# A change to a kernel

A Trainium2 kernel in raw Bass. Each change is traced through the code before it is run; then its result is given, and at the end why.

## The inputs

From the reference program:

~~~python
D_MODEL = 1024
BATCH = 1
SEQ = 256
DEPTH = 1
DEC_BATCH = 1
DEC_SEQ = 1024
PAST_LEN = 256
GRID_W = 64
N_DIR = 2
HG_WIDTH = 512
HG_HEADS = 4
HG_DK = 128
HG_DV = HG_WIDTH // HG_HEADS
HG_CHUNK = 16
LRU_WIDTH = 512
LRU_BLOCKS = 8
LRU_BLOCK = LRU_WIDTH // LRU_BLOCKS
LRU_C = 8.0
CONV_W = 4
CONV_LEFT = 2
D_FF = 4 * D_MODEL
EPS = 1e-6
POS_BASE = 10000.0
HG_QF = N_DIR * HG_HEADS * HG_DK
SPLITS = (HG_QF, 2 * HG_QF, 2 * HG_QF + HG_WIDTH, 2 * HG_QF + 2 * HG_WIDTH,
          2 * HG_QF + 2 * HG_WIDTH + LRU_WIDTH)
IN_COLS = 2 * HG_QF + 2 * HG_WIDTH + 2 * LRU_WIDTH
MIX_WIDTH = HG_WIDTH + LRU_WIDTH
kernel_name = "hybrid_hgrn2_rglru_diffusion_step"
_drawn_inputs = setup_inputs
def setup_inputs(seed: int = 0) -> dict:
    key = jax.random.key(seed)
    ks = jax.random.split(key, 26)
    def nrm(k, shape, s):
        return jax.random.normal(k, shape, jnp.float32) * s
    a8 = jax.random.uniform(ks[20], (DEPTH, N_DIR, LRU_WIDTH), jnp.float32, minval=0.9, maxval=0.999)
    a = a8 ** (1.0 / LRU_C)
    lam = jnp.log(a) - jnp.log1p(-a)
    return {
        'x_prompt': nrm(ks[0], (BATCH, SEQ, D_MODEL), 1.0),
        'x_sample': nrm(ks[1], (DEC_BATCH, DEC_SEQ, D_MODEL), 1.0),
        'c': nrm(ks[2], (DEC_BATCH, D_MODEL), 1.0),
        'state_hgrn': nrm(ks[3], (DEC_BATCH, DEPTH, N_DIR, HG_HEADS, HG_DK, HG_DV), 0.3),
        'state_rglru': nrm(ks[4], (DEC_BATCH, DEPTH, N_DIR, LRU_WIDTH), 0.5),
        'c_ctx': nrm(ks[5], (D_MODEL,), 1.0),
        'w_ada': nrm(ks[6], (DEPTH, D_MODEL, 6 * D_MODEL), 0.5 * D_MODEL ** -0.5),
        'b_ada': nrm(ks[7], (DEPTH, 6 * D_MODEL), 0.02),
        'norm1_gain': 1.0 + nrm(ks[8], (DEPTH, D_MODEL), 0.02),
        'norm2_gain': 1.0 + nrm(ks[9], (DEPTH, D_MODEL), 0.02),
        'w_in': nrm(ks[10], (DEPTH, D_MODEL, IN_COLS), D_MODEL ** -0.5),
        'hg_lb_logits': nrm(ks[11], (DEPTH + 1, N_DIR, HG_HEADS, HG_DK), 0.5),
        'hg_norm_gain': 1.0 + nrm(ks[12], (DEPTH, HG_HEADS, HG_DV), 0.02),
        'conv_w': nrm(ks[13], (DEPTH, CONV_W, LRU_WIDTH), CONV_W ** -0.5),
        'conv_b': nrm(ks[14], (DEPTH, LRU_WIDTH), 0.02),
        'lru_wa': nrm(ks[15], (DEPTH, N_DIR, LRU_BLOCKS, LRU_BLOCK, LRU_BLOCK), LRU_BLOCK ** -0.5),
        'lru_ba': nrm(ks[16], (DEPTH, N_DIR, LRU_WIDTH), 0.02),
        'lru_wx': nrm(ks[17], (DEPTH, N_DIR, LRU_BLOCKS, LRU_BLOCK, LRU_BLOCK), LRU_BLOCK ** -0.5),
        'lru_bx': nrm(ks[18], (DEPTH, N_DIR, LRU_WIDTH), 0.02),
        'lru_lambda': lam,
        'w_out': nrm(ks[21], (DEPTH, MIX_WIDTH, D_MODEL), MIX_WIDTH ** -0.5),
        'w_ff1': nrm(ks[22], (DEPTH, D_MODEL, D_FF), D_MODEL ** -0.5),
        'w_ff2': nrm(ks[23], (DEPTH, D_FF, D_MODEL), D_FF ** -0.5),
        'final_gain': 1.0 + nrm(ks[24], (D_MODEL,), 0.02),
    }
def setup_inputs(seed=0):
    import zlib
    import numpy as np
    out = dict(_drawn_inputs(seed))
    spreads = {}
    factors = {'state_hgrn': 64.0,
     'state_rglru': 3.594,
     'norm1_gain': 3.32,
     'norm2_gain': 18.345,
     'hg_norm_gain': 23.437,
     'lru_ba': 21.96,
     'lru_bx': 8.0,
     'final_gain': 24.529}
    for name, (base, spread) in spreads.items():
        noise = np.random.default_rng([zlib.crc32(name.encode()), seed]).standard_normal(out[name].shape)
        drawn = base * np.exp(spread * noise) if base else spread * noise
        out[name] = __import__('jax').numpy.asarray(drawn.astype(out[name].dtype))
    for name, factor in factors.items():
        out[name] = (out[name] * factor).astype(out[name].dtype)
    return out
~~~

## The kernel

This version passes the check below. Parts that the changes do not touch are left out, as marked.

~~~python
import concourse.bass as bass
from concourse import mybir
from contextlib import ExitStack
F32 = mybir.dt.float32
F32R = mybir.dt.float32r
I32 = mybir.dt.int32
ALU = mybir.AluOpType
ACT = mybir.ActivationFunctionType
P = 128
D_MODEL = 1024
CTX, LAT = 256, 1024
TOKENS = CTX + LAT
GRID_W = 64
KT = D_MODEL // P
IN_BLOCKS, FF_BLOCKS, ADA_BLOCKS = 32, 32, 48
HEADS, DIRS = 4, 2
CHUNKS = TOKENS // P
CTX_CHUNKS = CTX // P
EPS = 1e-6
LRU_C = 8.0
CONV_W, CONV_LEFT = 4, 2
TOK_BLOCKS = ((0, 256), (256, 512), (768, 512))
SEGS = ((0, CTX, 0), (CTX, LAT, 1))
GROUPS = ((0, 2), (2, 4), (6, 4))
T_V, T_GATE, T_Q0, T_F0, T_Q1, T_F1, T_LX, T_LG = range(8)
PER_HEAD = 8
VEC = {}
# ... lines 28 to 32 left out
NVEC = _at
LEVELS = 7
MASKED = 5
MASKS = 1 + DIRS * MASKED
POS_COLS = 4 * (LAT // GRID_W) + 4 * GRID_W
KB = 1024
BASE = 16512
AREA = BASE + 3840
class Ctx:
    pass
def ds(at, n=1):
    return bass.ds(at, n)
def peeled(eng, n, body):
    body(0)
    with eng.Fori(1, n) as i:
        body(i)
def first(i):
    return isinstance(i, int) and i == 0
def is_last(h):
    return isinstance(h, int) and h == HEADS - 1
def wait_apart(g, eng, sem, value):
    eng.wait_ge(sem, value)
    eng.wait_ge(g.constants_ready, 1)
def exact_product(nc, out, w_hi, w_lo, x_hi, x_lo, start, stop):
    nc.tensor.matmul(out, w_lo, x_hi, start=start, stop=False)
    nc.tensor.matmul(out, w_hi, x_lo, start=False, stop=False)
    return nc.tensor.matmul(out, w_hi, x_hi, start=False, stop=stop)
FOLD_STEPS = 7
def modulation_by_fold(ops, eng, g, raw, product, acc, i, step, acc_used, done):
    tiles_before, uses_before = i
    count = tiles_before * FOLD_STEPS
    n = 0
    for c, dst in enumerate((product, raw)):
        ops.tensor_tensor(dst.rearrange("p (k n) -> p k n", k=KT), raw.rearrange("p (k n) -> p k n", k=KT),
                          g.cond_s[:, :, c:c + 1].broadcast_to([P, KT, P]), ALU.mult).then_inc(step, 1)
        n += 1
        for half in (4 * P, 2 * P):
            eng.wait_ge(step, count + n)
            ops.tensor_tensor(dst[:, 0:half], dst[:, 0:half], dst[:, half:2 * half], ALU.add).then_inc(step, 1)
            n += 1
        if c == 0 and not first(uses_before):
            eng.wait_ge(acc_used, uses_before)
        eng.wait_ge(step, count + n)
        ops.tensor_tensor(acc[:, c, :], dst[:, 0:P], dst[:, P:2 * P], ALU.add).then_inc(done if c else step, 1)
        n += 1
    assert n == FOLD_STEPS + 1
def modulation_sum(nc, g, acc, column):
    for c in range(2):
        last = nc.tensor.matmul(column(c), acc[:, c, :], g.ones[:, 0:1], start=True, stop=True)
    return last
def at(nc, name, shape, dtype, kb):
    return nc.alloc_sbuf_tensor_at(name, shape, dtype, offset=AREA + int(kb * KB))
def modulation_and_input(nc, g, a):
    ctx = ExitStack()
    with ctx:
        sem = lambda n: ctx.enter_context(nc.semaphore(n))
# ... lines 89 to 95 left out
        product = at(nc, "fold_product", [P, 2, D_MODEL], F32, 191)
        acc = at(nc, "fold_acc", [P, 2, 2, P], F32, 187)
        consts_in, pos_in, cond_in, cond_ready = sem("consts_in"), sem("pos_in"), sem("cond_in"), sem("cond_ready")
        ada_in = [sem(f"ada_in{j}") for j in range(4)]
        ada_used = [sem(f"ada_used{j}") for j in range(4)]
        fold_step, acc_used = [sem(f"fold_step{j}") for j in range(2)], [sem(f"acc_used{j}") for j in range(2)]
        x_in = [sem(f"x_in{s}") for s in range(2)]
        x_used = [sem(f"x_used{s}") for s in range(2)]
        x_moved = [sem(f"x_moved{s}") for s in range(2)]
        squared = [sem(f"squared{s}") for s in range(2)]
        added_up = [sem(f"added_up{s}") for s in range(2)]
        summed = [sem(f"summed{s}") for s in range(2)]
        mod_ready, setup = sem("mod_ready"), sem("setup")
        n_lat = LAT // (2 * P)
        pos_r = pos[:, 0:4 * 16].rearrange("p (f r) -> p f r", f=4)
        pos_c = pos[:, 64:64 + 4 * 64].rearrange("p (f c) -> p f c", f=4)
        x = g.x_first
        block = ctx.enter_context(nc.Block())
        @block.sync
        def _(sp):
            def load_x(i):
                for s in range(2):
                    sp.wait_ge(x_used[s], i + 1)
                    sp.dma_start(x_tok[:, s, :], a["x_sample"][ds((i * 2 + s) * P, P), :]).then_inc(x_in[s], 16)
            def load_ada(i):
                for j in range(4):
                    if not first(i):
                        sp.wait_ge(ada_used[j], i)
                    sp.dma_start(ada_raw[:, j, :], a["w_ada"][ds(i * 4 + j), :, :].rearrange("a p n -> p (a n)")
                                 ).then_inc(ada_in[j], 16)
            sp.dma_start(g.ident[:, :], a["ident"]).then_inc(consts_in, 16)
            sp.dma_start(x_tok[:, 0, :], a["x_prompt"][0:P, :]).then_inc(x_in[0], 16)
            sp.dma_start(x_tok[:, 1, :], a["x_prompt"][P:2 * P, :]).then_inc(x_in[1], 16)
            load_ada(0)
            load_x(0)
            with sp.Fori(1, n_lat) as i:
                load_x(i)
                load_ada(i)
            for s in range(2):
                sp.dma_start(g.in_ring.raw[:, s, :], a["w_in"][s, :, :]).then_inc(g.in_ring.raw_in[s], 16)
        @block.gpsimd
        def _(pool):
            pool.wait_ge(cond_ready, 1)
            def fold(i):
                pool.wait_ge(ada_in[2], i * 16 + 16)
                modulation_by_fold(nc.gpsimd, pool, g, ada_raw[:, 2, :], product[:, 0, :], acc[:, 0, :, :], (i, i),
                                   fold_step[0], acc_used[0], ada_used[2])
            peeled(pool, n_lat, fold)
        @block.scalar
# ... lines 145 to 162 left out
        def _(pe):
            pe.wait_ge(consts_in, 16)
            def turn(i):
                for s in range(2):
                    pe.wait_ge(x_in[s], i * 16 + 16)
                    if not first(i):
                        pe.wait_ge(x_moved[s], i * 2)
                    for f in range(KT):
                        last = nc.tensor.transpose(g.bank[2 * s + f // 4][:, (f % 4) * P:(f % 4 + 1) * P],
                                                   x_tok[:, s, f * P:(f + 1) * P], g.ident[:, :])
                    last.then_inc(x_used[s], 1)
            def sums(i):
                pe.wait_ge(g.constants_ready, 1)
                for s in range(2):
                    pe.wait_ge(added_up[s], i + 1)
                    nc.tensor.matmul(g.bank[5][:, ds(i * 2 + s)], sq_sum[:, s, :], g.ones[:, 0:1],
                                     start=True, stop=True).then_inc(summed[s], 1)
            def modulation(i):
                for j in range(2):
                    pe.wait_ge(ada_in[j], i * 16 + 16)
                    for k in range(KT):
                        last = nc.tensor.matmul(g.bank[4][:, ds((i * 4 + j) * 2, 2)], ada_raw[:, j, k * P:(k + 1) * P],
                                                cond_s[:, k, :], start=(k == 0), stop=(k == KT - 1))
                    last.then_inc(ada_used[j], 1)
            def folded(i):
                for j in range(2):
                    pe.wait_ge(ada_used[2 + j], i + 1)
                    modulation_sum(nc, g, acc[:, j, :, :], lambda c: g.bank[4][:, ds((i * 4 + 2 + j) * 2 + c)]
                                   ).then_inc(acc_used[j], 1)
            turn(0)
            sums(0)
# ... lines 194 to 204 left out
        def _(dve):
# ... lines 206 to 213 left out
            def add_up(i):
                for s in range(2):
                    dve.wait_ge(squared[s], i + 1)
                    if not first(i):
                        dve.wait_ge(summed[s], i)
                    nc.vector.tensor_reduce(sq_sum[:, s, :], sq[:, s, :, :].rearrange("p k t -> p t k"),
                                            axis=mybir.AxisListType.X, op=ALU.add).then_inc(added_up[s], 1)
# ... lines 221 to 242 left out
            for j in range(2):
                dve.wait_ge(ada_used[j], n_lat)
                dve.wait_ge(acc_used[j], n_lat)
            nc.vector.tensor_tensor(g.mod[:, 0:16, :], g.bank[4][:, 0:32].rearrange("p (j c) -> p j c", c=2),
                                    g.v("b_ada", 0, 16).unsqueeze(2).broadcast_to([P, 16, 2]), ALU.add
# ... lines 248 to 255 left out
class Norm:
    PAIRS = KT // 2
    def __init__(self, nc, g, sem, name, x, gain_amp, shift, weights, source=None):
        self.nc, self.g, self.x, self.gain_amp, self.shift, self.weights, self.source = (
            nc, g, x, gain_amp, shift, weights, source)
        self.tmp = at(nc, name + "tmp", [P, 2, TOKENS], F32, 174)
        self.rstd_all = at(nc, name + "rstd_all", [P, TOKENS], F32, 184)
        self.root = at(nc, name + "root", [P, CHUNKS], F32, 190)
        self.rstd = at(nc, name + "rstd", [P, CHUNKS], F32, 190.125)
        self.rooted, self.rstd_ready, self.spread, self.rstd_all_ready = (
            sem(name + "rooted"), sem(name + "rstd_ready"), sem(name + "spread"), sem(name + "rstd_all_ready"))
        self.scaled = [sem(f"{name}scaled{s}") for s in range(2)]
        self.hi_done = [sem(f"{name}hi_done{s}") for s in range(2)]
        self.lo_done = [sem(f"{name}lo_done{s}") for s in range(2)]
    def wait_tile(self, eng, k):
        eng.wait_ge(self.lo_done[k % 2], len(SEGS) * (k // 2 + 1))
    @staticmethod
    def part(t, k, t0, n):
        return t[:, ds(k), t0:t0 + n].rearrange("p a t -> p (a t)")
    def sync(self, sp):
        for s in range(2):
            sp.dma_start(self.weights.raw[:, s, :], self.source[s, :, :]).then_inc(self.weights.raw_in[s], 16)
    def scalar(self, act):
# ... lines 279 to 281 left out
        for b, (t0, n) in enumerate(TOK_BLOCKS):
            act.wait_ge(self.spread, b + 1)
            nc.scalar.activation(self.rstd_all[:, t0:t0 + n], g.bank[b][:, 0:n], ACT.Copy
                                 ).then_inc(self.rstd_all_ready, 1)
        if self.source is not None:
            for s in range(2):
# ... lines 288 to 294 left out
    def tensor(self, pe):
        nc, g = self.nc, self.g
        pe.wait_ge(self.rstd_ready, 1)
        for b, (c0, kc) in enumerate(GROUPS):
            for c in range(kc):
                last = nc.tensor.matmul(g.bank[b][:, c * P:(c + 1) * P],
                                        self.rstd[:, c0 + c:c0 + c + 1].broadcast_to([P, P]), g.ident[:, :],
                                        start=True, stop=True)
            last.then_inc(self.spread, 1)
    def vector(self, dve):
        nc, g = self.nc, self.g
        dve.wait_ge(self.rooted, 1)
        nc.vector.reciprocal(self.rstd[:, :], self.root[:, :]).then_inc(self.rstd_ready, 1)
        dve.wait_ge(self.rstd_all_ready, len(TOK_BLOCKS))
        def scale(i):
            for s in range(2):
                if not first(i):
                    dve.wait_ge(self.lo_done[s], i * len(SEGS))
                for t0, n, c in SEGS:
                    nc.vector.scalar_tensor_tensor(self.tmp[:, s, t0:t0 + n], self.part(self.x, i * 2 + s, t0, n),
                                                   self.gain_amp(i * 2 + s, c), self.rstd_all[:, t0:t0 + n],
                                                   ALU.mult, ALU.mult).then_inc(self.scaled[s], 1)
        def low(i):
            for s in range(2):
                dve.wait_ge(self.hi_done[s], (i + 1) * len(SEGS))
                for t0, n, c in SEGS:
                    nc.vector.scalar_tensor_tensor(
                        self.part(g.h_lo, i * 2 + s, t0, n), self.tmp[:, s, t0:t0 + n], self.shift(i * 2 + s, c),
                        self.part(g.h_hi, i * 2 + s, t0, n).bitcast(F32), ALU.add, ALU.subtract
                    ).then_inc(self.lo_done[s], 1)
# ... lines 325 to 332 left out
    def first_products(self, pe, banks, signal):
        nc, g, w = self.nc, self.g, self.weights
        for s in range(2):
            pe.wait_ge(w.lo_ready[s], 1)
        for k in range(KT):
            self.wait_tile(pe, k)
            for s in range(2):
                for b, (t0, n) in enumerate(TOK_BLOCKS):
                    last = exact_product(nc, g.bank[banks[3 * s + b]][:, 0:n], w.hi[:, s, k * P:(k + 1) * P],
                                         w.lo[:, s, k * P:(k + 1) * P], g.h_hi[:, k, t0:t0 + n],
                                         g.h_lo[:, k, t0:t0 + n], k == 0, k == KT - 1)
                    if k == KT - 1:
                        last.then_inc(signal(s, b), 1)
def split_weights(nc, act, dve, i, s, ring):
    if act is not None:
        act.wait_ge(ring.raw_in[s], i * 16 + 16)
        if not first(i):
            act.wait_ge(ring.used[s], i)
        nc.scalar.activation(ring.hi[:, s, :], ring.raw[:, s, :], ACT.Copy).then_inc(ring.hi_ready[s], 1)
    if dve is not None:
        dve.wait_ge(ring.hi_ready[s], i + 1)
        nc.vector.tensor_tensor(ring.lo[:, s, :], ring.raw[:, s, :], ring.hi[:, s, :].bitcast(F32),
                                ALU.subtract).then_inc(ring.lo_ready[s], 1)
class Ring:
    def __init__(self, nc, name, kb, sem=None, raw_slots=2):
        if sem is not None:
            two = lambda n: [sem(f"{name}{n}{s}") for s in range(2)]
            self.raw_in, self.hi_ready, self.lo_ready, self.used = two("raw_in"), two("hi_ready"), two("lo_ready"), two("used")
        self.raw = at(nc, name + "raw", [P, raw_slots, D_MODEL], F32, kb)
        kb += 4 * raw_slots
        self.hi = at(nc, name + "hi", [P, 2, D_MODEL], F32R, kb)
        self.lo = at(nc, name + "lo", [P, 2, D_MODEL], F32R, kb + 8)
SLOTS = 3 * PER_HEAD
LEAD = 4
(S_SELF, S_LEVELS, S_HALF32, S_HALF64, S_KEYS, S_ADD, S_ADD2, S_OUT, S_OUT2, S_SUM, S_SPREAD) = (
    0, 1, 6, 7, 8, 9, 10, 11, 12, 13, 14)
S_GATES = 15
EARLY, LATE = (0, 1, 2, 4, 5, 6), (3, 7)
SPLIT_AT = {4: (0, 1), 5: (2, 3), 6: (4, 5)}
S_EARLY = 7
OUT_UNITS = 3 * KT
S_HEAD_SPLIT = S_GATES + 1
S_LATE_WEIGHTS = S_GATES + 3
FIRST_BANKS = (0, 1, 3, 4, 5, 6)
MIX_BANKS = (3, 4, 5, 6, 7)
STATE_ORDER = ((0, 0), (1, 0), (0, 1), (1, 2), (0, 2), (1, 1))
class Banks:
    def __init__(self, sem):
        uses = [("vt", n) for n in range(3)] + [("diag",)]
        uses += [("level", l, d) for l in range(MASKED) for d in range(DIRS)]
        uses += [("half32",), ("half64", 0), ("half64", 1)]
        uses += [("kt", d, n) for d, n in STATE_ORDER] + [("ds", d, n) for d, n in STATE_ORDER]
        uses += [("out", n) for n in range(3)] + [("sum",)] + [("spread", n) for n in range(3)]
        uses += [("lru", d, ax, b) for d in range(DIRS) for ax in range(2) for b in range(3)]
        self.where, self.count = {}, dict.fromkeys(MIX_BANKS, 0)
        for i, name in enumerate(uses):
            b = MIX_BANKS[i % len(MIX_BANKS)]
            self.where[name] = (b, self.count[b])
            self.count[b] += 1
        self.full = {b: sem(f"bank_full{b}") for b in MIX_BANKS}
        self.free = {b: sem(f"bank_free{b}") for b in MIX_BANKS}
    def bank(self, name):
        return self.where[name][0]
    def wait_free(self, eng, h, name):
        b, n = self.where[name]
        eng.wait_ge(self.free[b], h * self.count[b] + n + 1)
    def wait_full(self, eng, h, name):
        b, n = self.where[name]
        eng.wait_ge(self.full[b], h * self.count[b] + n + 1)
    def wait_read(self, eng, h, name):
        b, n = self.where[name]
        eng.wait_ge(self.free[b], h * self.count[b] + n + 2)
    def filled(self, ins, name):
        ins.then_inc(self.full[self.bank(name)], 1)
    def read(self, ins, name):
        ins.then_inc(self.free[self.bank(name)], 1)
def state_steps(d, n):
    c0, k = GROUPS[n]
    steps = []
    for c in (range(c0, c0 + k) if d == 0 else reversed(range(c0, c0 + k))):
        if c == (1, 0)[d]:
            steps.append((c, None))
        elif c != (CHUNKS - 1, CTX_CHUNKS)[d]:
            steps.append((c, c + 1 - 2 * d))
    return steps
def unit_bank(h, u):
    return FIRST_BANKS[u] if first(h) and u < 6 else u % 2
def early_units(step):
    n = SLOTS - S_EARLY
    return range(OUT_UNITS * (step - S_EARLY) // n, OUT_UNITS * (step - S_EARLY + 1) // n) if step >= S_EARLY else ()
STATE_STEPS = sum(len(state_steps(d, n)) - 1 for d, n in STATE_ORDER)
CONV_N = 7
SERIES = 8
SMALL_STEPS = 4 + 2 + 5 + (SERIES - 1) + 4
def small_constants(nc, dve, g, small, done, from_act):
    count = [0]
    def link(ins):
        count[0] += 1
        ins.then_inc(done, 1)
        dve.wait_ge(done, count[0])
    t = lambda i: small[:, i, :]
    vec = nc.vector
    lam = g.vecs[:, VEC["lam"]:VEC["lam"] + 8]
# ... lines 436 to 456 left out
def projections_and_mixers(nc, g, a):
    ctx = ExitStack()
    with ctx:
        ctx.enter_context(nc.cleanup_on_exit())
        sem = lambda n: nc.alloc_semaphore("mx_" + n)
# ... lines 462 to 464 left out
        norm = Norm(nc, g, sem, "norm1_", g.x_first, lambda k, c: g.amp1[:, ds(k), c], lambda k, c: g.m(k, c),
                    g.in_ring)
# ... lines 467 to 496 left out
        early_raw = buf("early_raw", [P, 6, TOKENS], 30)
# ... lines 498 to 505 left out
        ada_in, fold_step, acc_ready, acc_used = sem("ada_in"), sem("fold_step"), sem("acc_ready"), sem("acc_used")
# ... lines 507 to 522 left out
        early_in = [sem(f"early_in{k}") for k in range(6)]
# ... lines 524 to 531 left out
        QK_N = 2 + LEVELS * DIRS * 2
        def qk_count(level, d):
            return 1 + d if level == 0 else 2 + (2 * (level - 1) + d) * 2 + 2
        def turns(eng, project, mix, out):
            def turn(h, last):
                for u in range(SLOTS):
                    project(h, u, last)
                    if u < SLOTS - LEAD:
                        if not first(h):
                            mix(h - 1, u + LEAD)
                    else:
                        mix(h, u + LEAD - SLOTS)
            turn(0, False)
            with eng.Fori(1, HEADS - 1) as h:
                turn(h, False)
            turn(HEADS - 1, True)
            for step in range(LEAD, SLOTS):
                out(step)
                mix(HEADS - 1, step)
        block = ctx.enter_context(nc.Block())
        @block.sync
        def _(sp):
            def load_tile(h, t):
                sp.wait_ge(stored[t % 2], (h * (PER_HEAD // 2) + t // 2) * 16 + 16)
                sp.dma_start(tiles[t][:, :], g.proj[ds(h * PER_HEAD + t), :, :].rearrange("a p n -> p (a n)")
                             ).then_inc(tile_in[t], 16)
            def load_weights(h, j):
                s, i = j % 2, h * (PER_HEAD // 2) + j // 2
                if not first(i):
                    sp.wait_ge(lo_ready[s], i)
                    sp.dma_start(ring.raw[:, s, :], a["w_in"][ds(i * 2 + s), :, :].rearrange("a p n -> p (a n)")
                                 ).then_inc(raw_in[s], 16)
            def load_modulation(n):
                if not first(n):
                    sp.wait_ge(acc_ready, n)
                sp.dma_start(ada_raw[:, :], a["w_ada"][ds(16 + n), :, :].rearrange("a p n -> p (a n)")
                             ).then_inc(ada_in, 16)
            def project(h, u, last):
                if u % 3 == 1:
                    j = u // 3
                    if j + 2 < PER_HEAD:
                        load_weights(h, j + 2)
                    elif not last:
                        load_weights(h + 1, j + 2 - PER_HEAD)
                    if not (last and j == PER_HEAD - 1):
                        load_modulation(h * PER_HEAD + j + 1)
                if u == 11:
                    if first(h):
                        sp.wait_ge(spilled, 16)
                        sp.wait_ge(zeroed, 1)
# ... lines 582 to 585 left out
                if u == 13:
                    load_tile(h, T_F0)
                    if not first(h):
                        sp.wait_ge(head_stored, h * 16)
                    load_tile(h, T_GATE)
# ... lines 591 to 594 left out
            def mix(h, step):
                if step == 5:
                    if not first(h):
                        sp.wait_ge(tile_stored, h * 16)
                    load_tile(h, T_LX)
                    load_tile(h, T_LG)
                    if not first(h):
                        sp.wait_ge(last_stored, h * 32)
                    sp.wait_ge(states_zero, h * 2 + 2)
                    for d, c in ((0, CTX_CHUNKS), (1, CHUNKS - 1)):
                        sp.dma_start(state[d][:, c, :], a["state_hgrn"][d, ds(h), :, :].rearrange("a p n -> p (a n)")
                                     ).then_inc(states_in, 16)
                    for ax, w in enumerate(("lru_wa", "lru_wx")):
                        for half in range(2):
                            part = slice(64 * half, 64 * half + 64)
                            sp.dma_start(lru_w[part, 2 * ax:2 * ax + 2, part],
                                         a[w][:, ds(h * 2 + half), :, :].rearrange("r a d e -> d (r a) e")
                                         ).then_inc(lru_w_in, 16)
                if step == S_OUT2:
                    for d in range(DIRS):
                        bk.wait_read(sp, h, ("ds", d, 0))
                        sp.dma_start(a["new_hgrn"][d, ds(h), :, :].rearrange("a p n -> p (a n)"), last_state[d][:, :]
                                     ).then_inc(last_stored, 16)
                if step == S_GATES and not is_last(h):
                    sp.wait_ge(head_done, h + 1)
                    sp.dma_start(g.mix_out[ds(h), :, :].rearrange("a p n -> p (a n)"), gate[:, :]
                                 ).then_inc(head_stored, 16)
                if step == SLOTS - 1 and not is_last(h):
                    sp.wait_ge(tile_done, h + 1)
                    sp.dma_start(g.mix_out[ds(h + HEADS), :, :].rearrange("a p n -> p (a n)"), lg[:, :]
                                 ).then_inc(tile_stored, 16)
            def out(step):
                if step == LEAD:
                    sp.wait_ge(used[1], IN_BLOCKS // 2)
                    sp.wait_ge(head_stored, (HEADS - 1) * 16)
                    sp.wait_ge(tile_stored, (HEADS - 1) * 16)
                    sp.dma_start(out_raw[:, :], a["w_out"][0, :, :]).then_inc(out_in, 16)
                    for i, k in enumerate(EARLY):
                        sp.dma_start(early_raw[:, i, :], g.mix_out[k, :, :]).then_inc(early_in[i], 16)
                if step == LEAD + 2:
                    sp.wait_ge(acc_ready, IN_BLOCKS)
                    for s in range(2):
                        sp.wait_ge(stored[s], IN_BLOCKS // 2 * 16)
                    sp.dma_start(g.x[:, 0, :], g.x_scratch[:, 0:TOKENS]).then_inc(x_in[0], 16)
                    sp.dma_start(g.x[:, 1:KT, :].rearrange("p k t -> p (k t)"), g.x_scratch[:, TOKENS:KT * TOKENS]
                                 ).then_inc(x_in[1], 16)
                for u in early_units(step):
                    m, b = divmod(u, 3)
                    if b == 0 and m + 1 < KT:
                        sp.wait_ge(out_lo_ready, m + 1)
                        sp.dma_start(out_raw[:, :], a["w_out"][m + 1, :, :]).then_inc(out_in, 16)
                if step == S_HEAD_SPLIT:
                    sp.wait_ge(head_done, HEADS)
                    for j, k in enumerate(LATE):
                        sp.dma_start(late_raw[:, :, j, :], a["w_out"].rearrange("m p (k n) -> p m k n", k=KT)[:, :, k, :]
                                     ).then_inc(late_in, 16)
            load_modulation(0)
            sp.dma_start(masks[:, :, :], a["masks"]).then_inc(const_in, 16)
            sp.dma_start(g.x_scratch, g.x_first[:, :, :].rearrange("p k t -> p (k t)")).then_inc(spilled, 16)
            turns(sp, project, mix, out)
# ... lines 655 to 659 left out
        def _(pool):
            def fold(n):
                pool.wait_ge(ada_in, n * 16 + 16)
                modulation_by_fold(nc.gpsimd, pool, g, ada_raw[:, :], product[:, :], g.fold_acc, (n, n), fold_step,
                                   acc_used, acc_ready)
            peeled(pool, IN_BLOCKS, fold)
        @block.scalar
        def _(act):
            def to_sbuf(h, name, out, columns):
                bk.wait_full(act, h, name)
                bk.read(nc.scalar.activation(out, g.bank[bk.bank(name)][:, 0:columns], ACT.Copy), name)
            def flat(t, c0, kc):
                return t[:, c0:c0 + kc, :].rearrange("p c k -> p (c k)")
            def project(h, u, last):
                j, b = divmod(u, 3)
                s, i = j % 2, h * (PER_HEAD // 2) + j // 2
                t0, n = TOK_BLOCKS[b]
                if b == 0 and not first(i):
                    act.wait_ge(stored[s], i * 16)
                if b < 2:
                    act.wait_ge(unit_full[b], h * PER_HEAD + j + 1)
                else:
                    act.wait_ge(used[s], i + 1)
                nc.scalar.activation(stage[:, s, t0:t0 + n], g.bank[unit_bank(h, u)][:, 0:n], ACT.Copy).then_inc(staged[s], 1)
                if b == 2:
                    act.wait_ge(staged[s], i * 3 + 3)
                    act.dma_start(g.proj[ds(h * PER_HEAD + j), :, :].rearrange("a p n -> p (a n)"), stage[:, s, :]
                                  ).then_inc(stored[s], 16)
                if b == 0 and not (last and j == PER_HEAD - 1) and not (first(h) and j == 0):
                    split_weights(nc, act, None, h * (PER_HEAD // 2) + (j + 1) // 2, 1 - s, ring)
                if u == 17:
                    act.wait_ge(tile_in[T_Q0], h * 16 + 16)
# ... lines 692 to 773 left out
            def out_weights(m):
                act.wait_ge(out_in, m * 16 + 16)
                if m >= 2:
                    act.wait_ge(early_full, 3 * (m - 1))
                nc.scalar.activation(out_hi[:, m % 2, :], out_raw[:, :], ACT.Copy).then_inc(out_hi_ready, 1)
            def out(step):
                for i in SPLIT_AT.get(step - 1, ()):
                    act.wait_ge(early_in[i], 16)
                    nc.scalar.activation(early_hi[:, i, :], early_raw[:, i, :], ACT.Copy).then_inc(early_hi_ready, 1)
                if step == S_EARLY:
                    out_weights(0)
                for u in early_units(step):
                    m, b = divmod(u, 3)
                    if b == 0 and m + 1 < KT:
                        out_weights(m + 1)
                if step == S_HEAD_SPLIT:
                    act.wait_ge(head_done, HEADS)
                    nc.scalar.activation(late_hi[0][:, :], gate[:, :], ACT.Copy).then_inc(late_hi_ready, 1)
                if step == S_LATE_WEIGHTS:
                    act.wait_ge(late_in, 32)
                    nc.scalar.activation(late_w_hi[:, :, :, :], late_raw[:, :, :, :], ACT.Copy
                                         ).then_inc(late_w_hi_ready, 1)
            norm.scalar(act)
            act.wait_ge(small_dve, 3)
            nc.scalar.activation(lb, small[:, 5, :], ACT.Sigmoid).then_inc(small_act, 1)
# ... lines 799 to 812 left out
        def _(pe):
            def blocks(tensor, c, size, j):
                return tensor[:, c * P + size * j:c * P + size * j + size]
            def project(h, u, last):
                j, b = divmod(u, 3)
                s, i = j % 2, h * (PER_HEAD // 2) + j // 2
                t0, n = TOK_BLOCKS[b]
                if not (first(h) and u < 6):
                    if b == 0:
                        pe.wait_ge(lo_ready[s], i + 1)
                    if b == 2:
                        pe.wait_ge(staged[s], i * 3 + 1)
                    elif s == 1:
                        pe.wait_ge(staged[0], i * 3 + b + 2)
                    elif not first(i):
                        pe.wait_ge(staged[1], (i - 1) * 3 + b + 2)
                    for kt in range(KT):
                        ins = exact_product(nc, g.bank[u % 2][:, 0:n], ring.hi[:, s, kt * P:(kt + 1) * P],
                                            ring.lo[:, s, kt * P:(kt + 1) * P], g.h_hi[:, kt, t0:t0 + n],
                                            g.h_lo[:, kt, t0:t0 + n], kt == 0, kt == KT - 1)
                    ins.then_inc(used[s] if b == 2 else unit_full[b], 1)
                if b == 2:
                    pe.wait_ge(acc_ready, h * PER_HEAD + j + 1)
                    modulation_sum(nc, g, g.fold_acc, lambda c: g.bank[2][:, ds((h * PER_HEAD + j) * 2 + c)]
                                   ).then_inc(acc_used, 1)
            def square_scores(h, name):
                d = name[2]
                for c in range(CHUNKS):
                    for j in range(4):
                        ins = nc.tensor.matmul(g.bank[bk.bank(name)][32 * j:32 * j + 32, c * 32:(c + 1) * 32],
                                               blocks(k[d], c, 32, j), blocks(q[d], c, 32, j), start=True, stop=True)
                bk.filled(ins, name)
            def transpose(h, name, src, c0, kc):
                bk.wait_free(pe, h, name)
                for c in range(kc):
                    ins = nc.tensor.transpose(g.bank[bk.bank(name)][:, c * P:(c + 1) * P],
                                              src[:, (c0 + c) * P:(c0 + c + 1) * P], g.ident[:, :])
                bk.filled(ins, name)
            def mix(h, step):
                if step == S_SELF:
                    pe.wait_ge(tile_in[T_V], h * 16 + 16)
                    for n, (c0, kc) in enumerate(GROUPS):
                        transpose(h, ("vt", n), v, c0, kc)
                    bk.wait_free(pe, h, ("diag",))
                    pe.wait_ge(q_ready, h * 2 + 2)
                    pe.wait_ge(kf_ready, h * 4 + 4)
# ... lines 859 to 929 left out
                if step == S_SPREAD:
                    pe.wait_ge(rstd_ready, h + 1)
                    for n, (c0, kc) in enumerate(GROUPS):
                        bk.wait_free(pe, h, ("spread", n))
                        for c in range(kc):
# ... lines 935 to 938 left out
                if S_GATES <= step < S_GATES + 4:
                    d, ax = divmod(step - S_GATES, 2)
                    pe.wait_ge(conv, h * CONV_N + CONV_N)
                    pe.wait_ge(lru_w_in, h * 64 + 64)
                    for n, (t0, tn) in enumerate(TOK_BLOCKS):
                        name = ("lru", d, ax, n)
                        bk.wait_free(pe, h, name)
                        bk.filled(nc.tensor.matmul(g.bank[bk.bank(name)][:, 0:tn], lru_w[:, 2 * ax + d, :],
                                                   xc[:, t0:t0 + tn], start=True, stop=True), name)
            def out(step):
                for u in early_units(step):
                    m, b = divmod(u, 3)
                    t0, n = TOK_BLOCKS[b]
                    if u == 0:
                        pe.wait_ge(staged[1], IN_BLOCKS // 2 * 3)
                        pe.wait_ge(early_lo_ready, 6)
                    if b == 0:
                        pe.wait_ge(out_lo_ready, m + 1)
                    if u >= 2:
                        pe.wait_ge(early_added, u - 1)
                    for i, k in enumerate(EARLY):
                        ins = exact_product(nc, g.bank[u % 2][:, 0:n], out_hi[:, m % 2, k * P:(k + 1) * P],
                                            out_lo[:, m % 2, k * P:(k + 1) * P], early_hi[:, i, t0:t0 + n],
                                            early_lo[:, i, t0:t0 + n], i == 0, i == 5)
                    ins.then_inc(early_full, 1)
            norm.tensor(pe)
            norm.first_products(pe, FIRST_BANKS, lambda s, b: used[s] if b == 2 else unit_full[b])
            turns(pe, project, mix, out)
            pe.wait_ge(late_w_lo_ready, 1)
            pe.wait_ge(late_lo_ready, 2)
            for u in range(OUT_UNITS):
                m, b = divmod(u, 3)
                t0, n = TOK_BLOCKS[b]
                if u >= len(MIX_BANKS):
                    pe.wait_ge(late_added, u + 1 - len(MIX_BANKS))
                for j in range(2):
                    ins = exact_product(nc, g.bank[MIX_BANKS[u % len(MIX_BANKS)]][:, 0:n], late_w_hi[:, m, j, :],
                                        late_w_lo[:, m, j, :], late_hi[j][:, t0:t0 + n], late_lo[j][:, t0:t0 + n],
                                        j == 0, j == 1)
                ins.then_inc(late_full, 1)
            pe.wait_ge(x_sq_added, KT - 1)
            pe.wait_ge(late_added, OUT_UNITS)
            for c in range(CHUNKS):
                ins = nc.tensor.matmul(g.bank[5][:, c:c + 1], sq_sum[:, c * P:(c + 1) * P], g.ones[:, 0:1],
                                       start=True, stop=True)
            ins.then_inc(x_summed, 1)
        @block.vector
        def _(dve):
            def project(h, u, last):
                j, b = divmod(u, 3)
                if b == 0 and not (last and j == PER_HEAD - 1) and not (first(h) and j == 0):
                    split_weights(nc, None, dve, h * (PER_HEAD // 2) + (j + 1) // 2, 1 - j % 2, ring)
                if u == 19:
                    if not first(h):
                        dve.wait_ge(tile_done, h)
                    for d in range(DIRS):
# ... lines 995 to 1024 left out
            def states(h, order):
                for d, n in order:
# ... lines 1027 to 1031 left out
                    todo = state_steps(d, n)
                    for i, (c, into) in enumerate(todo):
                        if i:
                            dve.wait_ge(state_step, h * STATE_STEPS + state_at[d, n] + i)
# ... lines 1036 to 1062 left out
            def scan(h, d):
                dve.wait_ge(gap_root, h * 2 + d + 1)
                dve.wait_ge(ix_ready, h * 2 + d + 1)
                nc.vector.tensor_tensor(ig[d][:, :], ig[d][:, :], sq[:, :], ALU.mult).then_inc(u_ready, 1)
                dve.wait_ge(u_ready, h * 2 + d + 1)
                for t0, tn, c in SEGS:
                    view = lambda t: t[:, t0:t0 + tn] if d == 0 else t[:, t0:t0 + tn][:, ::-1]
                    nc.vector.tensor_tensor_scan(view(r[d]), view(dec), view(ig[d]),
                                                 g.v("h0", h + 4 * d) if c else 0.0, ALU.mult, ALU.add
                                                 ).then_inc(scanned, 1)
# ... lines 1073 to 1142 left out
            def out_weights(m):
                dve.wait_ge(out_hi_ready, m + 1)
                nc.vector.tensor_tensor(out_lo[:, m % 2, :], out_raw[:, :], out_hi[:, m % 2, :].bitcast(F32),
                                        ALU.subtract).then_inc(out_lo_ready, 1)
            def add_to_x(u, bank, added):
                m, b = divmod(u, 3)
                t0, n = TOK_BLOCKS[b]
                xs = g.x[:, m, t0:t0 + n]
                nc.vector.scalar_tensor_tensor(xs, g.bank[bank][:, 0:n], g.m(16 + m, int(b > 0)), xs, ALU.mult, ALU.add
                                               ).then_inc(added, 1)
            def out(step):
                if step == LEAD:
                    dve.wait_ge(acc_used, IN_BLOCKS)
                    nc.vector.tensor_tensor(g.mod[:, 16:48, :], g.bank[2][:, 0:64].rearrange("p (j c) -> p j c", c=2),
                                            g.v("b_ada", 16, 32).unsqueeze(2).broadcast_to([P, 32, 2]), ALU.add
# ... lines 1158 to 1196 left out
            def add_squares(m):
                dve.wait_ge(x_squared, m + 1)
                if m > 1:
                    dve.wait_ge(x_sq_added, m - 1)
                nc.vector.tensor_tensor(sq_sum[:, :], sq_sum[:, :], x_sq[:, m % 2, :], ALU.add).then_inc(x_sq_added, 1)
# ... lines 1202 to 1208 left out
def mlp(nc, g, a):
    ctx = ExitStack()
    with ctx:
        sem = lambda n: ctx.enter_context(nc.semaphore("ff_" + n))
        two = lambda n: [sem(f"{n}{s}") for s in range(2)]
        norm = Norm(nc, g, sem, "norm2_", g.x, lambda k, c: g.amp2[:, ds(k), c], lambda k, c: g.m(24 + k, c),
                    g.up_ring, a["w_ff1"])
# ... lines 1216 to 1225 left out
        DOWN_BANKS = 4
        UNITS = KT * 3
        unit_full = [sem(f"unit_full{u}") for u in range(DOWN_BANKS)]
        unit_added = [sem(f"unit_added{u}") for u in range(DOWN_BANKS)]
        PER = UNITS // DOWN_BANKS
        pairs = FF_BLOCKS // 2
        block = ctx.enter_context(nc.Block())
        def over_pairs(eng, step):
            step(0, 0)
            step(1, 1)
            with eng.Fori(1, (pairs - 2) // 2) as i:
                step(i * 2, 0)
                step(i * 2 + 1, 1)
            step(pairs - 2, 0)
        @block.sync
        def _(sp):
            def load_up(p, s):
                if not first(p):
                    sp.wait_ge(up_lo[s], p)
                sp.dma_start(up.raw[:, s, :], a["w_ff1"][ds(p * 2 + s), :, :].rearrange("a p n -> p (a n)")
                             ).then_inc(up_in[s], 16)
            def load_down(p, s):
                if not (first(p) and s == 0):
                    sp.wait_ge(down_lo, p * 2 + s)
                sp.dma_start(down.raw[:, 0, :], a["w_ff2"][ds(p * 2 + s), :, :].rearrange("a p n -> p (a n)")
                             ).then_inc(down_in, 16)
# ... lines 1252 to 1256 left out
            def step(p, parity):
                for s in range(2):
                    load_up(p + 2, s)
                for s in range(2):
                    load_down(p + 1, s)
# ... lines 1262 to 1266 left out
        def down_weights(p, s, act=None, dve=None):
            if act is not None:
                act.wait_ge(down_in, (p * 2 + s) * 16 + 16)
                if not first(p):
                    act.wait_ge(unit_full[(UNITS - 1) % DOWN_BANKS], p * PER)
                nc.scalar.activation(down.hi[:, s, :], down.raw[:, 0, :], ACT.Copy).then_inc(down_hi, 1)
            else:
                dve.wait_ge(down_hi, p * 2 + s + 1)
                nc.vector.tensor_tensor(down.lo[:, s, :], down.raw[:, 0, :], down.hi[:, s, :].bitcast(F32), ALU.subtract
                                        ).then_inc(down_lo, 1)
# ... lines 1277 to 1304 left out
            def step(p, parity):
                for s in range(2):
                    down_weights(p, s, act=act)
                hidden(p + 1, 1 - parity, act=act)
                for s in range(2):
                    split_weights(nc, act, None, p + 2, s, up)
# ... lines 1311 to 1318 left out
            def add(p, units):
                for u in units:
                    m, b = divmod(u, 3)
                    t0, n = TOK_BLOCKS[b]
                    dve.wait_ge(unit_full[u % DOWN_BANKS], p * PER + u // DOWN_BANKS + 1)
                    xs = g.x[:, m, t0:t0 + n]
                    nc.vector.scalar_tensor_tensor(xs, g.bank[3 + u % DOWN_BANKS][:, 0:n], g.m(40 + m, int(b > 0)), xs,
                                                   ALU.mult, ALU.add).then_inc(unit_added[u % DOWN_BANKS], 1)
# ... lines 1327 to 1330 left out
            def step(p, parity):
                for s in range(2):
                    down_weights(p, s, dve=dve)
                hidden(p + 1, 1 - parity, dve=dve)
                add(p, range(0, 8))
                for s in range(2):
                    split_weights(nc, None, dve, p + 2, s, up)
                add(p, range(8, UNITS))
# ... lines 1339 to 1349 left out
            def up_product(p):
                for s in range(2):
                    pe.wait_ge(up_lo[s], p + 1)
                    for b, (t0, n) in enumerate(TOK_BLOCKS):
                        after_first = isinstance(p, int) and p == 1 and s == 0
                        pe.wait_ge(hid_lo_ready, b + 1 if after_first else (p * 2 + s - 1) * 3 + b + 1)
                        for k in range(KT):
                            last = exact_product(nc, g.bank[b][:, 0:n], up.hi[:, s, k * P:(k + 1) * P],
                                                 up.lo[:, s, k * P:(k + 1) * P], g.h_hi[:, k, t0:t0 + n],
                                                 g.h_lo[:, k, t0:t0 + n], k == 0, k == KT - 1)
                        last.then_inc(up_used[s] if b == 2 else full[b], 1)
# ... lines 1361 to 1379 left out
            def step(p, parity):
                up_product(p + 1)
                down_product(p, parity)
            over_pairs(pe, step)
            down_product(pairs - 1, 1, up)
def output(nc, g, a):
    ctx = ExitStack()
    with ctx:
        sem = lambda n: ctx.enter_context(nc.semaphore("y_" + n))
# ... lines 1389 to 1400 left out
        def _(pe):
            for c in range(CHUNKS):
                if c >= SLOTS_Y:
                    pe.wait_ge(scaled, 2 * (c - SLOTS_Y) + 2)
                for f in range(KT):
                    last = nc.tensor.transpose(banks(c)[f // 4][:, (f % 4) * P:(f % 4 + 1) * P],
                                               g.x[:, f, c * P:(c + 1) * P], g.ident[:, :])
                last.then_inc(turned, 1)
        @block.scalar
        def _(act):
            def square(c):
                act.wait_ge(turned, c + 1)
                for half in range(2):
                    if c:
                        act.wait_ge(squared, 2 * c + half - 1)
                    nc.scalar.activation(squares[:, half, :], banks(c)[half][:, :], ACT.Square,
                                         accum_out=sums[:, c, half:half + 1]).then_inc(squared, 1)
# ... lines 1418 to 1426 left out
            def add(c):
                dve.wait_ge(squared, 2 * c + 2)
                nc.vector.tensor_tensor(total[:, c:c + 1], sums[:, c, 0:1], sums[:, c, 1:2], ALU.add
                                        ).then_inc(totalled, 1)
            def scale(c):
                dve.wait_ge(rstd_ready, c + 1)
                if c >= SLOTS_Y:
                    dve.wait_ge(stored[c % SLOTS_Y], c // SLOTS_Y * 16)
                for half in range(2):
                    part = slice(half * half_d, (half + 1) * half_d)
                    nc.vector.scalar_tensor_tensor(y[:, c % SLOTS_Y, part], banks(c)[half][:, :], rstd[:, c:c + 1],
                                                   gain[:, part], ALU.mult, ALU.mult).then_inc(scaled, 1)
# ... lines 1439 to 1450 left out
        def _(sp):
            sp.dma_start(gain[:, :], a["final_gain"].broadcast_to([P, D_MODEL])).then_inc(gain_in, 16)
            for c in range(CHUNKS):
                t = c * P
                sp.wait_ge(scaled, 2 * c + 2)
                sp.dma_start(a["y_prompt"][t:t + P, :] if t < CTX else a["y_sample"][t - CTX:t - CTX + P, :],
                             y[:, c % SLOTS_Y, :]).then_inc(stored[c % SLOTS_Y], 16)
            for s in range(SLOTS_Y):
                sp.wait_ge(stored[s], 16 * len(range(s, CHUNKS, SLOTS_Y)))
def backbone_step(nc, a):
    g = Ctx()
    low = [BASE]
    def const(name, shape, dtype=F32):
        size = 4
        for n in shape[1:]:
            size *= n
        t = nc.alloc_sbuf_tensor_at(name, shape, dtype, offset=low[0])
        low[0] += (size + 31) // 32 * 32
        assert low[0] <= AREA
        return t
# ... lines 1471 to 1473 left out
    g.fold_acc = const("fold_acc_rest", [P, 2, P])
# ... lines 1475 to 1479 left out
    g.proj = nc.dram_tensor("proj", [IN_BLOCKS, P, TOKENS], F32, kind="Internal").ap()
    g.mix_out = nc.dram_tensor("mix_out", [KT, P, TOKENS], F32, kind="Internal").ap()
    g.x_scratch = nc.dram_tensor("x_scratch", [P, KT * TOKENS], F32, kind="Internal").ap()
    def v(name, i, n=1):
        return g.vecs[:, ds(VEC[name] + i, n)]
# ... lines 1485 to 1487 left out
    with ctx:
        g.constants_ready = ctx.enter_context(nc.semaphore("constants_ready"))
        g.bank = [ctx.enter_context(nc.psum_tensor(f"bank{b}", [P, 512], F32)) for b in range(8)]
        sem = lambda n: ctx.enter_context(nc.semaphore(n))
# ... lines 1492 to 1509 left out
    def table(n):
        angle = np.arange(n, dtype=np.float32)[:, None] * omega
        both = np.concatenate([np.sin(angle), np.cos(angle)], 1)
        return both.reshape(n, 4, P).transpose(2, 1, 0).reshape(P, 4 * n)
    pos = np.concatenate([table(LAT // GRID_W), table(GRID_W)], 1).astype(np.float32)
    return {"ident": np.eye(P, dtype=np.float32), "masks": np.ascontiguousarray(masks), "pos": np.ascontiguousarray(pos)}
def kernel(**inputs):
# ... lines 1517 to 1520 left out
    def column_tiles(m):
        return m.reshape(KT, P, -1, P).transpose(2, 1, 0, 3).reshape(-1, P, KT * P)
    def cols(x):
        return x.reshape(-1, P).T
# ... lines 1525 to 1540 left out
    a = {n[3:]: nc.dram_tensor(n, x.shape, mybir.dt.from_np(x.dtype), kind="ExternalInput").ap()
         for n, x in arrays.items()}
    outs = {"y_prompt": (CTX, D_MODEL), "y_sample": (LAT, D_MODEL), "new_hgrn": (DIRS, HEADS, P, P), "new_lru": (P, 8)}
    for n, shape in outs.items():
        a[n] = nc.dram_tensor("out_" + n, shape, F32, kind="ExternalOutput").ap()
# ... lines 1546 to 1550 left out
~~~

## The check

Each version is built for the chip and then run in the instruction-level simulator with its race detector on. The run must end, and the outputs must be finite and agree with the reference within bounds. A version can fail by a data race, a semaphore race, a deadlock, NaN or inf, wrong values, a read of memory that it has not written, or a refusal by the build. The simulator fills memory that was never written with NaN and refuses most reads of bytes that still belong to an earlier tile.

## Change 1, to the kernel above

~~~diff
--- before.py
+++ after.py
@@ -118,7 +118,7 @@
                     sp.wait_ge(x_used[s], i + 1)
                     sp.dma_start(x_tok[:, s, :], a["x_sample"][ds((i * 2 + s) * P, P), :]).then_inc(x_in[s], 16)
             def load_ada(i):
-                for j in range(4):
+                for j in (2, 3, 0, 1):
                     if not first(i):
                         sp.wait_ge(ada_used[j], i)
                     sp.dma_start(ada_raw[:, j, :], a["w_ada"][ds(i * 4 + j), :, :].rearrange("a p n -> p (a n)")
@@ -368,8 +368,8 @@
     0, 1, 6, 7, 8, 9, 10, 11, 12, 13, 14)
 S_GATES = 15
 EARLY, LATE = (0, 1, 2, 4, 5, 6), (3, 7)
-SPLIT_AT = {4: (0, 1), 5: (2, 3), 6: (4, 5)}
-S_EARLY = 7
+SPLIT_AT = {4: (0,), 5: (1, 2), 6: (3, 4), 7: (5,)}
+S_EARLY = 8
 OUT_UNITS = 3 * KT
 S_HEAD_SPLIT = S_GATES + 1
 S_LATE_WEIGHTS = S_GATES + 3
@@ -629,8 +629,8 @@
                     sp.wait_ge(head_stored, (HEADS - 1) * 16)
                     sp.wait_ge(tile_stored, (HEADS - 1) * 16)
                     sp.dma_start(out_raw[:, :], a["w_out"][0, :, :]).then_inc(out_in, 16)
-                    for i, k in enumerate(EARLY):
-                        sp.dma_start(early_raw[:, i, :], g.mix_out[k, :, :]).then_inc(early_in[i], 16)
+                for i in {LEAD: (0, 1, 2), LEAD + 2: (3, 4, 5)}.get(step, ()):
+                    sp.dma_start(early_raw[:, i, :], g.mix_out[EARLY[i], :, :]).then_inc(early_in[i], 16)
                 if step == LEAD + 2:
                     sp.wait_ge(acc_ready, IN_BLOCKS)
                     for s in range(2):
@@ -831,10 +831,11 @@
                                             ring.lo[:, s, kt * P:(kt + 1) * P], g.h_hi[:, kt, t0:t0 + n],
                                             g.h_lo[:, kt, t0:t0 + n], kt == 0, kt == KT - 1)
                     ins.then_inc(used[s] if b == 2 else unit_full[b], 1)
-                if b == 2:
-                    pe.wait_ge(acc_ready, h * PER_HEAD + j + 1)
-                    modulation_sum(nc, g, g.fold_acc, lambda c: g.bank[2][:, ds((h * PER_HEAD + j) * 2 + c)]
-                                   ).then_inc(acc_used, 1)
+                if b == 2 and not (first(h) and j == 0):
+                    modulation(h * PER_HEAD + j)
+            def modulation(n):
+                pe.wait_ge(acc_ready, n + 1)
+                modulation_sum(nc, g, g.fold_acc, lambda c: g.bank[2][:, ds(n * 2 + c)]).then_inc(acc_used, 1)
             def square_scores(h, name):
                 d = name[2]
                 for c in range(CHUNKS):
@@ -962,6 +963,7 @@
                                             early_lo[:, i, t0:t0 + n], i == 0, i == 5)
                     ins.then_inc(early_full, 1)
             norm.tensor(pe)
+            modulation(0)
             norm.first_products(pe, FIRST_BANKS, lambda s, b: used[s] if b == 2 else unit_full[b])
             turns(pe, project, mix, out)
             pe.wait_ge(late_w_lo_ready, 1)
~~~

### Trace

1. The diff, hunk by hunk.
 - `load_ada` walks j as 2, 3, 0, 1: `ada_raw[:, j]`, `ada_used[j]`, `ada_in[j]`.
 - `SPLIT_AT` becomes 1, 2, 2, 1 tiles over keys 4 to 7, and `S_EARLY` goes 7 to 8: `early_hi`, `early_lo`, `out_weights`, banks 0 and 1.
 - The `early_raw` loads are split: i = 0, 1, 2 at step 4 and i = 3, 4, 5 at step 6: `early_in[i]`, `g.mix_out`.
 - PE `project` skips the modulation sum for h = 0, j = 0, and the body becomes `modulation(n)`: `acc_ready`, `acc_used`, `g.fold_acc`, bank 2.
 - PE calls `modulation(0)` between `norm.tensor(pe)` and `norm.first_products(...)`: bank 2, columns 0 and 1.

2. `load_ada`. Each j has its own slot and semaphores, so the order alters no count. For i = 0 there is no wait. For i = 1 the first wait is `ada_used[2]` at 1, met by pool `fold(0)`, whose load came from `load_ada(0)`. For i = 3 it is `ada_used[2]` at 3, met by `fold(2)`, which waits `acc_used[0]` at 2, given by `folded(1)`. Could PE need the j = 0 load of trip i before it gives that? The PE loop order is in lines 194 to 204, left out. Every printed wait of `load_ada(i)` names trip i-1 or older data, already issued. No printed line makes a cycle.

3. `SPLIT_AT` on ScalarE. `out(step)` runs for steps 4 to 23 and takes `SPLIT_AT.get(step - 1, ())`. Step 5 splits tile 0, step 6 tiles 1 and 2, step 7 tiles 3 and 4, step 8 tile 5, and `out_weights(0)` follows at step 8. Six tiles in all, and PE's `pe.wait_ge(early_lo_ready, 6)` at u = 0 now stands at step 8. The VectorE half of these splits is left out.

4. `early_units` with `S_EARLY` = 8: n = 16. Step 8 gives 24*0//16 to 24*1//16 = [0, 1), step 9 gives [1, 3), step 10 gives [3, 4), step 23 gives [22, 24). All 24 units appear once. At step 8, SP waits `out_lo_ready` at 1 and loads column tile 1, while ScalarE's `out_weights(1)` waits `out_in` at 32. That matches two loads of 16 each. For m = 2 the wait `early_full` at 3 is met by PE units 0 to 2, issued by step 9, before ScalarE reaches u = 3 at step 10, where `out_weights(2)` is called. This agrees.

5. Split loads. Do tiles 3 to 5 still follow their stores? The waits `head_stored` and `tile_stored` at 48 stay at step 4, ahead of both groups on SP. The tiles k = 4, 5, 6 are those stored under `tile_stored` for h = 0, 1, 2, so step 6 is later than needed. ScalarE first wants tile 3 at step 7, and SP issues it at step 6 ahead of its wait for `acc_ready` at 32. Between the two groups SP runs `mix(3, 4)` and `mix(3, 5)`. The printed waits there, such as `stored`, `last_stored` and `states_zero`, name no early tile. The split closes on the printed lines; the addresses of the neighbouring buffers are left out.

6. The count of modulation sums. Previously n = 0 to 31 was summed once per b == 2. Now n = 0 comes from the direct call and n = 1 to 31 from `project`. `acc_used` still ends at 32. Pool `fold(1)` waits `acc_used` at 1 before rewriting `acc`, and SP `load_modulation(1)` waits `acc_ready` at 1. The move gives the increment sooner, so neither starves. `modulation` is defined before the call runs, so the name resolves.

7. What does bank 2 hold at the new call? `norm.tensor` loops over `GROUPS = ((0, 2), (2, 4), (6, 4))` with `g.bank[b][:, c * P:(c + 1) * P]`. For b = 2 there are 4 matmuls, filling columns 0 to 511 of bank 2 with the spread 1/rms for tokens 768 to 1279. The last one increments `spread` to 3.

8. Who reads that? ScalarE in `Norm.scalar`: `act.wait_ge(self.spread, b + 1)`, then `nc.scalar.activation(self.rstd_all[:, t0:t0 + n], g.bank[b][:, 0:n], ACT.Copy)`. For b = 2, t0 = 768 and n = 512, so the read covers the whole bank. Its completion raises `rstd_all_ready` to 3.

9. Does anything hold `modulation(0)` until that read is done? PE's next instructions after the third spread group are `pe.wait_ge(acc_ready, 1)` and two matmuls to `g.bank[2][:, ds(0 * 2 + c)]`, columns 0 and 1, both with `start=True`. `acc_ready` comes from pool `fold(0)`, which waits `ada_in` at 16 from SP's unguarded `load_modulation(0)`, then its own `fold_step` counts. Pool's lines just before the fold are left out. No printed line of that chain waits for `rstd_all_ready` or any ScalarE increment. The wait on `spread` orders the read after the earlier PE write only, not before the later one.

10. How was this ordered at the old place? The sum stood in `project(0, 2)`, after `first_products`. That function calls `wait_tile`, which waits `lo_done`; VectorE raises `lo_done` after `scale`, and `scale` follows `dve.wait_ge(self.rstd_all_ready, len(TOK_BLOCKS))`. So the ScalarE read of bank 2 was finished first. The new call stands ahead of that chain and loses it.

11. Consequence. The Trainium skill's page "PSUM — Partial Sum Buffer" states that a TensorE write and a ScalarE read of one bank and quadrant at the same time collide, whatever the columns. Here the columns also overlap: if the write comes first, the factors of tokens 768 and 769 are replaced. PE's in-order matmuls give no ordering against ScalarE. Whether the fold usually lands later is a matter of time, not of a semaphore.

12. `first_products` itself uses `FIRST_BANKS = (0, 1, 3, 4, 5, 6)`, so the sum parked in bank 2 survives it. That part of the move is sound.

13. Weighing. The reordered loads, the split schedule and the early tile loads close on the printed waits, with some lines left out. The early `modulation(0)` write to bank 2 is unordered with ScalarE's copy of the same bank on every schedule that the printed semaphores allow. A race detector is expected to report it first; wrong values would only be a possible consequence. The forecast is a data race on bank 2.

Verdict before the run: it fails with a data race (chance of passing: 5 in 100).

### Result

The version failed with a data race.

~~~text
PsumBankConflict: PSUM bank conflict (core 0): PE WRITE(bank2) and the earlier Activation READ(bank2) both use PSUM bank 2, partitions 0-31, and nothing orders them: the earlier instruction is Activation instruction #20 and engine PE is only synchronized with Activation instructions through #17.
Prior Instruction I-1265 : ACT Activation wait:S[mx_norm1_spread]>=3 out=[dt.float32@norm1_rstd_all_671_set+768:[[1280, 128], [1, 512]]] in=[dt.float32@bank2_set:[[512, 128], [1, 512]], 0, 1, 0] func=ActivationFunctionType.Copy  update:S[mx_norm1_rstd_all_ready]++1
Current Instruction I-2171 :  PE Matmult wait:S[mx_acc_ready]>=1 out=[dt.float32@bank2_set:[[512, 128], [1, 1]]] in=[dt.float32@ones_50_set:[[128, 128], [1, 1]], dt.float32@fold_acc_rest_55_set:[[256, 128], [1, 128]]] start_tensor_calc=True stop_tensor_calc=True tile_size=(128, 128) tile_position=(0, 0) 
~~~

## Trying a fix

Step 9 found it: I-2171, PE's `modulation(0)` matmul, waits only for `mx_acc_ready` at 1, so it is unordered with I-1265, Activation #20, the `rstd_all` copy from bank 2 at column offset 768. PE knows Activation only through #17. A wait for that copy is missing.

~~~diff
--- before.py
+++ after.py
@@ -964,4 +964,5 @@
                     ins.then_inc(early_full, 1)
             norm.tensor(pe)
+            pe.wait_ge(norm.rstd_all_ready, len(TOK_BLOCKS))
             modulation(0)
             norm.first_products(pe, FIRST_BANKS, lambda s, b: used[s] if b == 2 else unit_full[b])
~~~

The third `rstd_all_ready` increment comes from the bank 2 copy itself, so PE writes after that read. The copy needs only `spread` at 3, which PE has already issued, so the wait makes no cycle. The sum stays ahead of `first_products`, and no count changes. What remains is a second fault hidden behind the first, in the left-out VectorE half of the splits or a buffer shared with the later tile loads. That is the smaller risk. Chance of passing: 86 in 100.

The patched version passed the check.

The run confirms that the added wait orders PE's first sum after ScalarE's bank 2 copy; the patched version was not run on a chip. It cures the fault and keeps every part of the change. It gives up only the overlap of PE's first sum with those copies.

In the try's cause, "from bank 2 at column offset 768" misplaces the number: 768 is the offset in `rstd_all`, and the bank is read from 0.

## Why change 1 failed

The deciding rule, from the message and the Trainium skill's PSUM page, is that two engines need ordering on a shared bank and quadrant. Before the change, the wait for `lo_done` in `first_products` supplied it, since VectorE raises `lo_done` only after its own wait for `rstd_all_ready`.

By that page an actual overlap on a chip raises `PSUM_COLLISION` and gives the reader wrong data. Whether the timing meets on a chip is not run.

The trace in hindsight. The forecast was right. Steps 7 to 10 decided it.

One detail is false. Step 5 says of the printed waits in `mix(3, 4)` and `mix(3, 5)` that they "name no early tile". `mix(3, 5)` also has `sp.wait_ge(tile_stored, h * 16)`, a wait for 48, which covers the stores of tiles 4, 5 and 6; it was already met at step 4.

The pass of the patched version supports the reordered loads and the split schedule of steps 2 to 5 in the simulator, though no run tested either alone. Steps 2, 3, 5 and 9 leaned partly on left-out lines. The missing order in step 9 is confirmed by the message's synchronization count.

To carry over. When a PE write is moved earlier into a PSUM bank and quadrant that another engine still evacuates, check that PE waits for that read's completion, either directly or through a chain of waits that begins at it. A semaphore that PE raised to start the read, or one from an unrelated producer, does not order it.
